# A change to a kernel

A Trainium2 kernel in raw Bass. Each change is traced through the code before it is run; then its result is given, and at the end why.

## The inputs

From the reference program:

~~~python
D_MODEL = 1024
BATCH = 1
SEQ = 512
DEPTH = 1
N_HEADS = 16
HEAD_DIM = 64
N_KV = 4
HPG = N_HEADS // N_KV
ATTN_DIM = N_HEADS * HEAD_DIM
KV_DIM = N_KV * HEAD_DIM
CMP_BLOCK = 32
CMP_STRIDE = 16
CMP_HIDDEN = 256
SEL_BLOCK = 64
N_SEL = 16
WINDOW = 512
Q_BLOCK = 128
FORCE_BONUS = 1e4
LRU_WIDTH = 1024
LRU_BLOCKS = 16
LRU_BW = LRU_WIDTH // LRU_BLOCKS
CONV_W = 4
LRU_C = 8.0
D_FF = -(-8 * D_MODEL // 768) * 256
IN_DIM = ATTN_DIM + 6 * KV_DIM + 3 * N_HEADS + 2 * LRU_WIDTH + 2 * D_MODEL
EPS = 1e-6
DEPTH_2 = 2
GRID_W = 64
ROPE_THETA = 10000.0
NEG_INF = -1e30
N_GROUPS = 4
GROUP_WIDTH = D_MODEL // N_GROUPS
MIX_WIDTH = N_GROUPS * GROUP_WIDTH
D_FF_2 = 256 * ((8 * D_MODEL // 3 + 255) // 256)
NA_HEAD_DIM = 64
NA_HEADS = GROUP_WIDTH // NA_HEAD_DIM
NA_KH = 8
NA_KW = 16
MLA_HEADS = 4
MLA_V = GROUP_WIDTH // MLA_HEADS
MLA_NOPE = 64
MLA_ROPE = 32
MLA_Q_RANK = D_MODEL // 4
MLA_KV_RANK = D_MODEL // 8
DIFF_HEADS = 4
DIFF_V = GROUP_WIDTH // DIFF_HEADS
def setup_inputs(seed=0):
    out = dict(first_inputs(seed))
    for name, value in second_inputs(seed + 1).items():
        if name != "x":
            out[name + "_2"] = value
    return out
def setup_inputs(seed=0):
    import zlib
    import numpy as np
    out = dict(_drawn_inputs(seed))
    spreads = {}
    factors = {'norm1_g': 4.44,
     'q_norm_g': 8.0,
     'k_norm_g': 8.0,
     'cmp_pos_k': 8.0,
     'cmp_b1_k': 8.0,
     'cmp_b2_k': 8.0,
     'cmp_b1_v': 6.263,
     'cmp_b2_v': 3.48,
     'lru_ba': 8.0,
     'lru_bi': 8.0,
     'norm2_g': 3.509,
     'na_q_norm_2': 4.889,
     'na_k_norm_2': 4.862,
     'mla_q_lat_norm_2': 4.467,
     'mla_q_norm_2': 5.121,
     'mla_k_norm_2': 4.423,
     'diff_q_norm_2': 5.297,
     'diff_k_norm_2': 7.058,
     'diff_subln_2': 2.979,
     'gqa_q_norm_2': 6.218,
     'gqa_k_norm_2': 5.61,
     'ffn2_norm_2': 2.892,
     't5_bias_2': 3.555,
     'na_rpb_2': 4.652}
    for name, (base, spread) in spreads.items():
        noise = np.random.default_rng([zlib.crc32(name.encode()), seed]).standard_normal(out[name].shape)
        drawn = base * np.exp(spread * noise) if base else spread * noise
        out[name] = __import__('jax').numpy.asarray(drawn.astype(out[name].dtype))
    for name, factor in factors.items():
        out[name] = (out[name] * factor).astype(out[name].dtype)
    return out
~~~

## The kernel

This version passes the check below. Parts that the changes do not touch are left out, as marked.

~~~python
from contextlib import ExitStack
import math
import numpy as np
import concourse.bass as bass
from concourse import mybir
F32 = mybir.dt.float32
F32R = mybir.dt.float32r
ACT = mybir.ActivationFunctionType
ALU = mybir.AluOpType
AX = mybir.AxisListType
P = 128
T = 512
TB = T // P
D = 1024
KC = D // P
F = 2816
FC = F // P
EPS = 1e-6
RING = 4
AHEAD = 3
UNIT = KC * P
NH, NG, HPG, HD = 16, 4, 4, 64
ATT = NH * HD
KV = NG * HD
CMP_L, CMP_S, CMP_H = 32, 16, 256
# ... lines 26 to 34 left out
LAYERS = 2
# ... lines 36 to 43 left out
MD = MN + MR
BUCKETS, MAXDIST = 32, 128
# ... lines 46 to 48 left out
        self.sem, self.total, self.base = sem, 0, 0
    def up(self, times=1, by=1):
        self.total += times * by
        return self.sem, by
    def at(self, n):
        return self.sem, n + self.base
    def all(self):
        return self.sem, self.total
# ... lines 57 to 59 left out
    rows, at = {}, [0, 0]
    def add(t, name, n):
        rows[name] = (t, at[t])
# ... lines 63 to 100 left out
        for i, (rows, h0) in enumerate(chunks):
# ... lines 102 to 232 left out
        for loads in ([len(entry)] if isinstance(entry, list) else [1] * (2 * FC)):
# ... lines 234 to 237 left out
def load_weights(k, upto):
# ... lines 239 to 269 left out
def act_splits(k, act, n):
    while k.act_next <= min(n, k.units - 1):
        act_split(k, act, k.act_next)
        k.act_next += 1
def dve_splits(k, dve, n):
    while k.dve_next <= min(n, k.units - 1):
        dve_split(k, dve, k.dve_next)
        k.dve_next += 1
# ... lines 278 to 286 left out
        last = mm(out, whi, lo(kc), start=False, stop=stop and kc == kcs - 1)
    return last
def first_unit(k, pe, first):
    sem, total = first
# ... lines 291 to 294 left out
def handover(k, pe_waits=True):
# ... lines 296 to 300 left out
    def _(pe):
        pe.drain().then_inc(k.pe_finished.sem, 1)
        for other in ("scalar", "vector", "gpsimd") if pe_waits else ():
            pe.wait_ge(done[other], n)
    @k.block.scalar
    def _(act):
        act.drain().then_inc(k.act_finished.sem, 1)
        for other in ("tensor", "vector", "gpsimd"):
            act.wait_ge(done[other], n)
    @k.block.vector
    def _(dve):
        dve.drain().then_inc(k.dve_finished.sem, 1)
        for other in ("tensor", "scalar", "gpsimd"):
            dve.wait_ge(done[other], n)
    @k.block.gpsimd
    def _(pool):
        pool.drain().then_inc(k.pool_finished.sem, 1)
        for other in ("tensor", "scalar", "vector"):
            pool.wait_ge(done[other], n)
    stage(k)
def update(k, make, write, written, gain, units=0, close=None):
# ... lines 322 to 326 left out
    def _(pe):
        for j in range(KC):
            make(pe, j)
    squares, summed = k.sq_used.at(KC - 1), k.ssum_done.up()
    def sum_squares(pe):
        pe.wait_ge(*squares)
        nc.tensor.matmul(ssum[:, :], k.ones[:, :], k.sq[:, 0, :], start=True, stop=True).then_inc(*summed)
        if close:
            pe.wait_ge(*gained)
            nc.tensor.matmul(k.bank[5][:, :], k.ones[:, :], close[1][:, 0, :], start=True, stop=True)\
                .then_inc(*k.close_link.up())
    k.sum_squares, gained = sum_squares, k.gsq_used.at(KC - 1)
# ... lines 339 to 400 left out
def add_product(k, hi, lo, kcs, scale, ready):
    nc, n0, c0, per = k.nc, k.unit, k.chunk, len(kcs)
    sem, total = ready.all()
    def make(pe, j):
# ... lines 405 to 407 left out
        at = 0
# ... lines 409 to 415 left out
    def write(dve, j):
        dve.wait_ge(k.units_done.sem, n0 + (j + 1) * per)
        nc.vector.scalar_tensor_tensor(out=k.xT[:, j, :], in0=k.bank[(c0 + j) % 4][:, :], scalar=scale,
                                       in1=k.xT[:, j, :], op0=ALU.mult, op1=ALU.add).then_inc(k.acc_read.sem, 1)
    k.chunk += KC
    return make, write, lambda j: (k.acc_read.sem, c0 + j + 1)
def ffn(k, scale, gain, closed=None, close=None, out=None):
    nc = k.nc
    stage(k)
    with ExitStack() as mem:
        def sb(name, shape, dt=F32):
            return mem.enter_context(nc.sbuf_tensor(k.name(name), shape, dt))
        uhi, ulo = sb("uhi", [P, FC, T], F32R), sb("ulo", [P, FC, T], F32R)
        gate, up, th = sb("gate", [P, 2, T]), sb("up", [P, 2, T]), sb("th", [P, 2, T])
        n0, c0, loops = k.unit, k.chunk, FC // 2
        bank = [k.bank[(c0 + u) % 4] for u in range(4)]
# ... lines 432 to 462 left out
        def _(dve):
# ... lines 464 to 488 left out
            if closed is not None:
                root = k.sq[:, 1, :]
                dve.wait_ge(*k.close_root.all())
                nc.vector.reciprocal(root, root).then_inc(*k.close_root.up())
                dve.wait_ge(*k.close_root.all())
                for j in range(KC):
                    nc.vector.scalar_tensor_tensor(out=k.xT[:, j, :], in0=k.xT[:, j, :], scalar=closed[:, j:j + 1],
                                                   in1=root, op0=ALU.mult, op1=ALU.mult).then_inc(*k.x_new.up())
                dve.wait_ge(*k.x_new.all())
# ... lines 498 to 505 left out
        handover(k, pe_waits=False)
def project(k, chunks, into, heads, norms=None):
# ... lines 508 to 511 left out
    bank = lambda c: k.bank[(c0 + c) % 4]
# ... lines 513 to 521 left out
    def _(pe):
        inputs = first_unit(k, pe, k.h_lo.all())
        for c in range(n + 1):
            if c < n:
                rows = chunks[c]["rows"]
                pe.wait_ge(k.lo_split.sem, n0 + c + 1)
                if c0 + c >= 4:
                    pe.wait_ge(k.acc_read.sem, c0 + c - 3)
                products(k, bank(c)[0:rows, :], (n0 + c) % RING, KC, rows, 0, lambda j: k.hhi[:, j, :],
# ... lines 531 to 536 stand in the diff
                if i == 0:
                    pe.wait_ge(*k.stage_ready)
                pe.wait_ge(*k.sq_ready.at(i + 1))
                nc.tensor.matmul(k.bank[4][0:heads, :], into[0:rows, chunks[c - 1]["norm"], :], k.sq[0:rows, i % 2, :],
                                 start=i == 0, stop=i == len(normed) - 1).then_inc(*k.sq_used.up())
# ... lines 542 to 555 left out
    def _(act):
        for c in range(n + 1):
            act_splits(k, act, n0 + min(c, n - 1) + AHEAD)
            if c < n:
                ch = chunks[c]
                if "norm" in ch:
                    i = normed.index(c)
                    act.wait_ge(k.acc_read.sem, c0 + c + 1)
                    if i >= 2:
                        act.wait_ge(*k.sq_used.at(i - 1))
                    nc.scalar.activation(k.sq[0:ch["rows"], i % 2, :], ch["dest"], ACT.Square)\
                        .then_inc(*k.sq_ready.up())
                if "blocks" in ch:
                    for h, (both, hi, _) in enumerate(ch["blocks"]):
                        act.wait_ge(*k.both_ready.at(2 * blocked.index(c) + h + 1))
                        nc.scalar.copy(hi, both).then_inc(*k.dup_hi.up())
# ... lines 572 to 578 left out
            if c == scaled:
                act.wait_ge(*k.sq_used.at(len(normed)))
                nc.scalar.activation(rn[0:heads, :], k.bank[4][0:heads, :], ACT.Sqrt, bias=k.eps[0:heads, 0:1])\
                    .then_inc(*k.std_ready.up())
                act.wait_ge(*k.rn_ready.at(1))
                nc.scalar.copy(rhi[0:heads, :], rn[0:heads, :]).then_inc(*k.rn_split.up())
            for i in beside(c):
                if "reorder" in items[i]:
                    act.wait_ge(*k.xn_done.at(i + 1))
                    nc.scalar.copy(*items[i]["reorder"]).then_inc(*k.reordered.up())
    @k.block.vector
    def _(dve):
        dve.wait_ge(*k.rinv_ready.all())
# ... lines 592 to 605 left out
        def low(c):
            for h, (both, hi, lo) in enumerate(chunks[c]["blocks"]):
                dve.wait_ge(*k.dup_hi.at(2 * blocked.index(c) + h + 1))
                nc.vector.tensor_tensor(lo, both, hi.bitcast(F32), ALU.subtract).then_inc(*k.dup_lo.up())
        for c in range(n + 1):
            dve_splits(k, dve, n0 + min(c, n - 1) + AHEAD)
            if c < n:
# ... lines 613 to 615 left out
                if c in turned and turned.index(c) >= 2:
                    dve.wait_ge(k.tiles_turned.sem, int(turn_end[turned.index(c) - 1]))
# ... lines 618 to 623 stand in the diff
                add_positions(c)
            if c == scaled:
                dve.wait_ge(*k.std_ready.at(1))
                nc.vector.reciprocal(rn[0:heads, :], rn[0:heads, :]).then_inc(*k.rn_ready.up())
                dve.wait_ge(*k.rn_split.at(1))
                nc.vector.tensor_tensor(rlo[0:heads, :], rn[0:heads, :], rhi[0:heads, :].bitcast(F32), ALU.subtract)\
                    .then_inc(*k.rn_ready.up())
            for i in beside(c):
                dve.wait_ge(*k.spread_done.at(i + 1))
                nc.vector.scalar_tensor_tensor(out=items[i]["out"], in0=items[i]["src"], scalar=items[i]["gain"],
                                               in1=k.bank[5 - i % 2][:, :], op0=ALU.mult, op1=ALU.mult)\
# ... lines 635 to 640 stand in the diff
        last = k.nc.tensor.matmul(k.bank[5 - i % 2][0:item["rows"], :], back[0:heads, item["norm"], 0:item["rows"]],
                                  part[0:heads, :], start=part is rhi, stop=part is rlo)
    last.then_inc(*k.spread_done.up())
def turn_tiles(k, pe, chunk):
    for b in range(0, len(chunk["turn"]), 4):
# ... lines 646 to 649 left out
        for e, src in enumerate(chunk["turn"][b:b + 4]):
            rows = chunk["turn_rows"]
            last = k.nc.tensor.transpose(k.bank[6 + j % 2][:, e * P:e * P + rows[1] - rows[0]], src,
                                         k.ident[rows[0]:rows[1], rows[0]:rows[1]])
        last.then_inc(k.tiles_turned.sem, 1)
def copy_tiles(k, act, chunk):
    for b in range(0, len(chunk["turn"]), 4):
# ... lines 657 to 660 left out
        src = k.bank[6 + j % 2][:, :].rearrange("p (e c) -> p e c", e=4)[:, :, 0:width]
        if "heads" in chunk:
            src = src.rearrange("p e (h d) -> p e h d", h=chunk["heads"])
        k.nc.scalar.copy(chunk["tiles"][:, b:b + 4], src).then_inc(k.tiles_copied.sem, 1)
def head_scales(k, rn, rhi, rlo, heads):
# ... lines 666 to 668 left out
    def _(act):
        act.wait_ge(*used)
        nc.scalar.activation(rn[0:heads, :], k.bank[4][0:heads, :], ACT.Sqrt, bias=k.eps[0:heads, 0:1])\
            .then_inc(*k.std_ready.up())
    ready = k.std_ready.all()
    @k.block.vector
    def _(dve):
        dve.wait_ge(*ready)
        nc.vector.reciprocal(rn[0:heads, :], rn[0:heads, :]).then_inc(*k.rn_ready.up())
    inverted = k.rn_ready.all()
    @k.block.scalar
    def _(act):
        act.wait_ge(*inverted)
        nc.scalar.copy(rhi[0:heads, :], rn[0:heads, :]).then_inc(*k.rn_split.up())
    high = k.rn_split.all()
    @k.block.vector
    def _(dve):
        dve.wait_ge(*high)
        nc.vector.tensor_tensor(rlo[0:heads, :], rn[0:heads, :], rhi[0:heads, :].bitcast(F32), ALU.subtract)\
            .then_inc(*k.rn_ready.up())
# ... lines 689 to 710 left out
                nc.tensor.matmul(k.bank[7][0:it["rows"], :], it["rope"][0][0:it["rows"], 0:it["rows"]],
                                 tmp[0:it["rows"], r % 2, :], start=True, stop=True).then_inc(*k.rot_done.up())
    @k.block.scalar
    def _(act):
        for i in range(n):
            it = items[i]
            if "split" in it:
                act.wait_ge(*k.xn_done.at(i + 1))
                nc.scalar.copy(it["split"][0], it["out"]).then_inc(*k.lat_hi.up())
# ... lines 720 to 743 left out
                last = nc.vector.scalar_tensor_tensor(out=part, in0=it["src"][a:b], scalar=it["gain"][a:b],
                                                      in1=k.bank[5 - i % 2][a:b, :], op0=ALU.mult, op1=ALU.mult)
# ... lines 746 to 756 left out
    def _(pool):
        for r, i in enumerate(ropes):
            rows = items[i]["rows"]
            pool.wait_ge(*k.xn_done.at(i + 1))
            if r >= 1:
                pool.wait_ge(*k.rope_out.at(r))
            nc.gpsimd.tensor_tensor(tmp[0:rows, 3, :], tmp[0:rows, r % 2, :], items[i]["rope"][1][0:rows, :], ALU.mult)\
                .then_inc(*k.rope_cos.up())
def attention(k, groups, mem, builds=(), bias_ready=None, ready=None, splits=None):
    nc = k.nc
    stage(k)
    sb = lambda name, shape: mem.enter_context(nc.sbuf_tensor(k.name(name), shape, F32))
    prob, probT = sb("prob", [P, 2, T]), sb("probT", [P, 3, T])
    low, scale = sb("low", [P, 8]), sb("scale", [P, 4, TB])
# ... lines 771 to 839 left out
    def _(dve):
        def finish(g):
            r = scale[:, g % 4, :]
            dve.wait_ge(*k.pv_done.at(TB * (g + 1)))
            nc.vector.reciprocal(r, mixed(g)[:, :, HD]).then_inc(*k.scale_ready.up())
# ... lines 845 to 857 left out
        for t in range(n + late):
            if t < n:
# ... lines 860 to 862 left out
                col, bias = low[:, t % 8:t % 8 + 1], steps[t]["bias"]
# ... lines 864 to 879 left out
    def _(pool):
        for a, g in enumerate(adds):
            pool.wait_ge(*k.o_read.at(g + 1))
            if a >= 1:
                pool.wait_ge(*k.o_added.at(a))
            out = groups[g]["out"]
            nc.gpsimd.tensor_tensor(out, out, part[:, a % 2, :].rearrange("p (t d) -> p t d", t=TB), ALU.add)\
                .then_inc(*k.o_added.up())
def gelu_steps(k, z, zz, act_ready, dve_ready, z_ready):
    nc = k.nc
    def on_act(act, use):
        act.wait_ge(*z_ready(use))
        nc.scalar.activation(zz(use), z(use), ACT.Square).then_inc(*act_ready.up())
    def on_act_tanh(act, use):
        act.wait_ge(*dve_ready.at(2 * use + 2))
        nc.scalar.activation(zz(use), zz(use), ACT.Tanh, scale=math.sqrt(2.0 / math.pi)).then_inc(*act_ready.up())
# ... lines 896 to 900 left out
    def on_dve_end(dve, use, link):
        dve.wait_ge(*act_ready.at(2 * use + 2))
        nc.vector.tensor_scalar(zz(use), zz(use), 0.5, 0.5, ALU.mult, ALU.add).then_inc(*link.up())
# ... lines 904 to 958 stand in the diff
def first_block(k, w):
    nc = k.nc
    with ExitStack() as block_mem:
        def sb(name, shape, dt=F32, mem=block_mem, side=None):
            return mem.enter_context(nc.sbuf_tensor(k.name(name), shape, dt, side=side))
        with ExitStack() as att_mem:
            def asb(name, shape, dt=F32):
                return sb(name, shape, dt, att_mem)
            kT = asb("kT", [P, 4, T])
            vals = [asb(f"vals{b}", [P, TB, NG, HD + 1]) for b in range(2)]
            gates = asb("gates", [P, TB, 3 * NH])
            kcmp, vcmp = asb("kcmp", [P, NG, 32]), asb("vcmp", [P, NG, HPG * HD])
            otok = asb("otok", [P, TB, ATT])
            q_mem = att_mem.enter_context(ExitStack())
            with ExitStack() as scale_mem:
                ssb = lambda name, shape, dt=F32: sb(name, shape, dt, scale_mem, "right")
                back = ssb("back1", [NORM1_HEADS, 12, P], F32R)
# ... lines 976 to 984 stand in the diff
                        compress(k, w, mem, dhi, dlo, kcmp, vcmp, gates)
                        handover(k)
                q = sb("q", [P, NH, T], F32, q_mem)
                cmp_mem = ExitStack()
                bias, mask = sb("cmpbias", [P, TB, NH * 32], F32, cmp_mem), sb("cmpmask", [P, TB, 32], F32, cmp_mem)
                @k.block.gpsimd
                def _(pool):
                    pool.dma_start(bias[:, :, :], k.consts["cmpbias"]).then_inc(*k.stage_landed.up(by=16))
                    pool.dma_start(mask[:, :, :], k.consts["cmpmask"]).then_inc(*k.stage_landed.up(by=16))
                first_norms(k, otok, q, kT, back, scales)
                handover(k)
            with cmp_mem as mem:
                compressed_attention(k, mem, q, kcmp, vcmp, gates, otok, bias, mask)
# ... lines 998 to 1010 left out
def first_projection(k, mem, otok, kT, vals, gates, dhi, dlo, back, scales):
    nc = k.nc
    sb = lambda name, shape: mem.enter_context(nc.sbuf_tensor(k.name(name), shape, F32))
    into, tmp, both = sb("into1", [P, 12, NORM1_HEADS]), sb("proj", [P, 2, T]), sb("both", [P, 2, CMP_S, 32])
    @k.block.gpsimd
    def _(pool):
        for b in range(2):
            pool.memset(vals[b][:, :, :, HD], 1.0).then_inc(*k.q_zero.up())
        pool.dma_start(into[:, :, :], k.consts["into1"]).then_inc(*k.stage_landed.up(by=16))
        pool.dma_start(back[:, :, :], k.consts["back1"].bitcast(F32R)).then_inc(*k.stage_landed.up(by=16))
# ... lines 1021 to 1023 left out
    def _(dve):
        for b in range(2):
            for e in range(2):
                nc.vector.tensor_copy(swapped[64 * e:64 * e + 64, b, :], pos[b][64 - 64 * e:P - 64 * e, 0:16])\
                    .then_inc(*k.small_ready.up())
        dve.wait_ge(*k.small_ready.all())
# ... lines 1030 to 1036 left out
        chunks.append(dict(rows=P, dest=raw_queries(otok, c), norm=c))
# ... lines 1038 to 1043 left out
    chunks.append(dict(rows=3 * NH, dest=tmp[0:3 * NH, 0, :], turn_rows=(0, 3 * NH),
                       turn=[tmp[0:3 * NH, 0, i * P:(i + 1) * P] for i in range(TB)], tiles=gates[:, :, :]))
    project(k, chunks, into, NORM1_HEADS)
    head_scales(k, *scales, NORM1_HEADS)
def first_norms(k, otok, q, kT, back, scales):
    nc = k.nc
    gain = k.std[:, 0:1]
    @k.block.gpsimd
    def _(pool):
        for c in range(0, NH, HPG):
            r = 64 * (1 - c // HPG % 2)
            pool.memset(q[r:r + HD, c:c + HPG, :], 0.0).then_inc(*k.q_zero.up())
    @k.block.vector
    def _(dve):
        nc.vector.tensor_scalar(gain, vector(k, "q_norm_g")[:, 0:1], -HD ** -0.5, None, ALU.mult)\
            .then_inc(*k.small_ready.up())
        dve.wait_ge(*k.small_ready.all())
# ... lines 1061 to 1063 left out
        items.append(dict(norm=c, rows=P, src=raw_queries(otok, c), out=None, parts=halves, gain=gain))
    items += [dict(norm=KC + c, rows=P, src=kT[:, c, :], out=kT[:, c, :],
                   gain=vector(k, "k_norm_g", 1 + c // 2)[:, 0:1]) for c in range(4)]
    normalize(k, items, back, *scales[1:], NORM1_HEADS)
def causal_attention(k, mem, q, kT, vals, gates, otok):
    nc = k.nc
    sb = lambda name, shape: mem.enter_context(nc.sbuf_tensor(k.name(name), shape, F32))
    dist, bias = sb("dist", [P, T]), sb("bias", [P, 2, T])
    @k.block.gpsimd
    def _(pool):
        pool.dma_start(dist[:, :], k.consts["dist"]).then_inc(*k.stage_landed.up(by=16))
        pool.wait_ge(*k.stage_landed.all())
# ... lines 1076 to 1092 left out
    def _(pe):
        for c in range(KC):
            if c >= 4:
                pe.wait_ge(*k.side_lo.at(c - 3))
            for b in range(TB):
                last = nc.tensor.transpose(k.bank[c % 4][:, b * P:(b + 1) * P], tok[:, b, c * P:(c + 1) * P],
                                           k.ident[:, :])
            last.then_inc(*k.side_turned.up())
    @k.block.scalar
    def _(act):
        for c in range(KC):
            act.wait_ge(*k.side_turned.at(c + 1))
            nc.scalar.copy(hi[:, c, :], k.bank[c % 4][:, :]).then_inc(*k.side_hi.up())
    @k.block.vector
    def _(dve):
        for c in range(KC):
            dve.wait_ge(*k.side_hi.at(c + 1))
            nc.vector.tensor_tensor(lo[:, c, :], k.bank[c % 4][:, :], hi[:, c, :].bitcast(F32), ALU.subtract)\
                .then_inc(*k.side_lo.up())
def spread(ap, n, at=None):
# ... lines 1113 to 1117 left out
    sb = lambda name, shape, dt=F32: mem.enter_context(nc.sbuf_tensor(k.name(name), shape, dt))
# ... lines 1119 to 1239 left out
    sb = lambda name, shape: mem.enter_context(nc.sbuf_tensor(k.name(name), shape, F32))
# ... lines 1241 to 1318 left out
def recurrence(k, w, lhi, llo):
    nc = k.nc
    with ExitStack() as mem:
        sb = lambda name, shape, dt=F32: mem.enter_context(nc.sbuf_tensor(k.name(name), shape, dt))
# ... lines 1323 to 1326 left out
        half, sp, e = sb("half", [P, 2, KC]), sb("sp", [P, 7, KC]), sb("sse", [P, KC])
        lam, cw, cb = vector(k, "lru_lambda"), vector(k, "conv_w"), vector(k, "conv_b")
        n0, c0 = k.unit, k.chunk
        bank = lambda c, e: k.bank[(c0 + 2 * c + e) % 4]
        @k.block.gpsimd
        def _(pool):
            pool.memset(wg[:, :, :, :], 0.0).then_inc(*k.wg_zero.up())
            pool.wait_ge(*k.wg_zero.all())
            for g, name in enumerate(("lru_wa", "lru_wi")):
                src = w[name][0].rearrange("(c h) i j -> h i c j", h=2)
                for h in range(2):
                    pool.dma_start(wg[64 * h:64 * h + 64, g, :, 64 * h:64 * h + 64], src[h])\
                        .then_inc(*k.stage_landed.up(by=16))
# ... lines 1340 to 1471 left out
        sb = lambda name, shape, dt=F32: mem.enter_context(nc.sbuf_tensor(k.name(name), shape, dt))
# ... lines 1473 to 1475 left out
        bank = lambda e: k.bank[(c0 + e) % 4]
        @k.block.tensor
        def _(pe):
            for j in range(KC):
                for e, (hi, lo) in enumerate(sides):
                    n = 4 * j + e
                    pe.wait_ge(k.lo_split.sem, n0 + n + 1)
                    pe.wait_ge(k.acc_read.sem, c0 + n - 3)
                    products(k, bank(e)[:, :], (n0 + n) % RING, KC, P, 0, lambda c: hi[:, c, :],
                             lambda c: lo[:, c, :]).then_inc(k.units_done.sem, 1)
# ... lines 1486 to 1520 left out
        handover(k, pe_waits=False)
def mix(k, w, l):
    nc = k.nc
    stage(k)
    with ExitStack() as out_mem:
        def sb(name, shape, dt=F32, mem=out_mem, side=None):
            return mem.enter_context(nc.sbuf_tensor(k.name(name), shape, dt, side=side))
        with ExitStack() as qk, ExitStack() as kr_mem:
# ... lines 1529 to 1533 left out
            lam, gain = qsb("lam", [P, P + 8]), qsb("gain", [P, 4])
            with ExitStack() as mem:
# ... lines 1536 to 1554 left out
                def _(dve):
                    for i, (name, dim) in enumerate((("na_q_norm_2", 64), ("diff_q_norm_2", 32), ("gqa_q_norm_2", 64),
                                                     ("mla_q_norm_2", MD))):
                        nc.vector.tensor_scalar(gain[:, i:i + 1], vector(k, name, l)[:, 0:1], -float(dim) ** -0.5, None,
                                                ALU.mult).then_inc(*k.small_ready.up())
                    dve.wait_ge(*k.small_ready.all())
# ... lines 1561 to 1597 left out
                with ExitStack() as tm:
# ... lines 1599 to 1601 left out
                    items = [dict(norm=11 + c, rows=P, src=raw[:, 6 + c, :], out=raw[:, 6 + c, :],
                                  gain=vector(k, *lat[c])[:, 0:1], split=(k.hhi[:, c, :], k.hlo[:, c, :]))
# ... lines 1604 to 1624 left out
        handover(k, pe_waits=False)
def mixers(k, mem, l, near, latent, diff, shared, parted, lam, ytok):
    nc = k.nc
    (qA, kA, vA), (qB, kB, vB), (qC, kC, vC), (qD, kD, vD) = near, latent, diff, shared
    bias = mem.enter_context(nc.sbuf_tensor(k.name("nabias"), [P, 4, 3, 256], F32))
    t5, wide, mask = bias_views(k, ytok)
# ... lines 1631 to 1650 left out
    def _(pool):
        pool.wait_ge(*loaded)
        for h in range(4):
            for o in range(3):
                nc.gpsimd.tensor_tensor(bias[:, h, o, :].rearrange("p (r j) -> p r j", j=32),
                                        wide[:, h, :, 16 - 8 * o:48 - 8 * o],
                                        mask[:, o, :].rearrange("p (r j) -> p r j", j=32), ALU.add)\
                    .then_inc(*k.na_ready.up())
# ... lines 1659 to 1661 left out
    def _(pool):
        pool.wait_ge(*na_ready)
        for s in range(2):
            pool.wait_ge(*k.qk_done.at(ends[2 + s]))
            if s:
                pool.wait_ge(*k.slot_zeroed.at(s))
            r = 64 * (1 - s)
            pool.memset(k.hhi[r:r + 64, 4 * s:4 * s + 4, :].bitcast(F32), 0.0).then_inc(*k.slot_zeroed.up())
        pool.wait_ge(*k.slot_zeroed.at(2))
# ... lines 1671 to 1735 left out
        groups.append(dict(steps=[dict(pairs=[(q[:, u * P:(u + 1) * P], key) for q, key in
                                              ((qhi, khi), (qhi, klo), (qlo, khi))], width=T, bias=None,
                                       values=[vB[:, t, h, :] for t in range(TB)]) for u in range(TB)],
                           out=ytok[:, :, GW + h * 64:GW + h * 64 + 64], add=False, factor=None))
    for h in range(4):
        heads = []
        for u in range(TB):
# ... lines 1743 to 1745 left out
            heads.append(dict(pairs=three(slice(u * P, (u + 1) * P), *slot[h % 2][0:2], keys), width=256,
                              bias=bias[:, h, {0: 0, 3: 2}.get(cb, 1), :],
                              values=[vA[:, 2 * cb + e, h, :] for e in range(2)]))
        groups.append(dict(steps=heads, out=ytok[:, :, h * 64:h * 64 + 64], add=False, factor=None))
# ... lines 1750 to 1756 left out
    for h in range(4):
        for m in range(2):
            q, key = slot[h % 2][2 * m:2 * m + 2]
            groups.append(dict(steps=[dict(pairs=[(q[:, u * P:(u + 1) * P], key)], width=T,
                                           bias=t5[:, h, u * P:u * P + T],
# ... lines 1762 to 1764 left out
    attention(k, groups, mem, bias_ready=(4 * TB, na_ready), ready=ready, splits=splits)
# ... lines 1766 to 1771 left out
    def _(dve):
        for i in range(2):
            a, b = lam[:, 64 * i:64 * i + 32], lam[:, 64 * i + 32:64 * i + 64]
            nc.vector.tensor_tensor_reduce(out=a, in0=a, in1=b, scale=1.0, scalar=0.0, op0=ALU.mult, op1=ALU.add,
                                           accum_out=s(i)).then_inc(*k.lam_dot.up())
    dots = k.lam_dot.all()
    @k.block.scalar
    def _(act):
        act.wait_ge(*dots)
        nc.scalar.activation(s(2, 2), s(0, 2), ACT.Exp).then_inc(*k.lam_exp.up())
    done = k.lam_exp.all()
    @k.block.vector
    def _(dve):
        dve.wait_ge(*done)
        nc.vector.tensor_tensor(s(4), s(3), s(2), ALU.subtract).then_inc(*k.lam_dot.up())
        dve.wait_ge(*k.lam_dot.all())
        nc.vector.tensor_scalar(s(5), s(4), -lambda_init(l), None, ALU.add)
# ... lines 1789 to 1791 left out
def load_biases(k, pool, l):
    r = lambda a: a.bitcast(F32R)
    t5 = k.hlo[:, 0:7, :].rearrange("p c t -> p (c t)").rearrange("p (h t) -> p h t", h=4)
# ... lines 1795 to 1798 left out
def latent_heads(k, w, l, kr, qB, kB, vB, gain):
    nc = k.nc
    with ExitStack() as mem:
        sb = lambda name, shape, dt=F32: mem.enter_context(nc.sbuf_tensor(k.name(name), shape, dt))
        qraw, vt, sq = sb("qraw", [P, 4, T]), sb("vt", [P, 4, T]), k.sq
# ... lines 1804 to 1808 left out
        bank = lambda c: k.bank[(c0 + c) % 4]
        heads = [qraw[0:MD, h, :] for h in range(4)] + [kB[0:MD, h, :] for h in range(4)]
        @k.block.gpsimd
        def _(pool):
            pool.dma_start(into[:, :, :], k.consts["intom"]).then_inc(*k.stage_landed.up(by=16))
            pool.dma_start(back[:, :, :], k.consts["backm"].bitcast(F32R)).then_inc(*k.stage_landed.up(by=16))
            for tile, name in ((cos, "mlacos"), (sin, "mlasin"), (rot, "mlarot")):
                pool.dma_start(tile[:, :], k.consts[name]).then_inc(*k.stage_landed.up(by=16))
        k.stage_ready = k.stage_landed.all()
        @k.block.gpsimd
        def _(pool):
            pool.wait_ge(*k.stage_ready)
            load_biases(k, pool, l)
# ... lines 1822 to 1872 left out
        items += [dict(norm=4 + h, rows=MD, src=kB[0:MD, h, :], out=kB[0:MD, h, :],
                       gain=vector(k, "mla_k_norm_2", l)[0:MD, 0:1], rope=rope) for h in range(4)]
        normalize(k, items, back, *scales[1:], 8, tmp)
        @k.block.gpsimd
        def _(pool):
            pool.wait_ge(*k.stage_landed.all())
        handover(k)
def group_norms(k, l, ytok, yhi, ylo):
    nc = k.nc
    stage(k)
    with ExitStack() as mem:
        sb = lambda name, shape: mem.enter_context(nc.sbuf_tensor(k.name(name), shape, F32))
        sq, ms, yf = sb("ysq", [P, 2, D]), sb("yms", [P, TB, 8]), sb("yf", [P, 2, T])
# ... lines 1886 to 1946 left out
def finish(k, make, write, written, gain, tiles, out):
# ... lines 1948 to 1952 left out
    bank = lambda j: k.bank[5 + j % 3][:, :]
# ... lines 1954 to 1989 left out
    def _(act):
# ... lines 1991 to 2003 left out
        for j in (6, 7):
            act.wait_ge(*k.x_turned.at(j + 1))
            for b in range(TB):
                last = nc.scalar.activation(tiles[j][:, b * P:(b + 1) * P], bank(j)[:, b * P:(b + 1) * P], ACT.Identity,
                                            scale=root[:, b:b + 1])
            last.then_inc(*k.out_act.up())
            act.wait_ge(*k.out_act.at(j - 5))
            act.dma_start(columns(out, j), blocks(tiles[j])).then_inc(k.x_stored, 16)
    @k.block.vector
    def _(dve):
        def turned(j):
            dve.wait_ge(*k.x_turned.at(j + 1))
# ... lines 2016 to 2021 left out
        dve.wait_ge(*k.std_ready.at(1))
        nc.vector.reciprocal(root[:, :], root[:, :]).then_inc(*k.root_ready.up())
# ... lines 2024 to 2029 left out
    def _(sp):
        for j in (0, 4, 1, 2, 5, 3):
            sp.wait_ge(*(k.out_dve.at(j + 1) if j < 4 else k.out_pool.at(j - 3)))
            sp.dma_start(columns(out, j), blocks(tiles[j])).then_inc(k.x_stored, 16)
        sp.wait_ge(k.x_stored, 16 * KC)
# ... lines 2035 to 2046 left out
def build(nc, w, consts, out):
    with ExitStack() as ctx:
        sb = lambda n, shape, dt=F32: ctx.enter_context(nc.sbuf_tensor(n, shape, dt))
        sem = lambda n: ctx.enter_context(nc.semaphore(n))
        k = Kernel()
        k.nc, k.consts = nc, consts
        k.signals = [Signal(sem(n)) for n in SIGNALS]
        (k.hi_split, k.lo_split, k.units_done, k.acc_read, k.pe_finished, k.act_finished, k.dve_finished,
         k.pool_finished, k.x_new, k.x_turned, k.x_copied, k.h_hi, k.h_lo, k.sq_ready, k.sq_used, k.ssum_done, k.std_ready,
         k.rinv_ready, k.tanh_ready, k.silu_ready, k.u_ready, k.u_hi, k.u_lo, k.vec_zeroed, k.vec_turned, k.vec_ready,
         k.t5_done, k.t5_ready, k.stage_landed, k.both_ready, k.dup_hi, k.dup_lo, k.gathered, k.tiles_turned, k.tiles_copied,
         k.rn_ready, k.rn_split, k.xn_done, k.spread_done, k.rope_cos, k.rot_done, k.rope_sin, k.rope_out, k.reordered, k.lat_hi,
         k.lat_lo, k.lat_done, k.kr_copied, k.small_ready, k.q_zero, k.na_ready, k.qk_done, k.exp_done, k.p_turned, k.pt_copied, k.pv_done,
# ... lines 2060 to 2064 left out
         k.merge_tanh, k.merge_sum, k.parted, k.part_hi, k.latent_split, k.offsets_landed, k.slot_zeroed, k.padded, k.keys_split, k.y_sq, k.y_sums, k.y_ms, k.y_root, k.y_link, k.y_normed, k.yf_ready, k.lam_dot,
         k.lam_exp) = k.signals
        def signal(n):
# ... lines 2068 to 2073 stand in the diff
        k.unit = k.chunk = k.act_next = k.dve_next = k.phase = k.turns = k.copies = k.names = 0
        def name(n):
            k.names += 1
            return f"{n}_{k.names}"
# ... lines 2078 to 2085 stand in the diff
        k.raw = sb("raw", [P, RING, UNIT])
        k.whi, k.wlo = sb("whi", [P, RING, UNIT], F32R), sb("wlo", [P, RING, UNIT], F32R)
        k.rinv, k.std, k.sq = sb("rinv", [P, T]), sb("std", [P, T]), sb("sq", [P, 2, T])
        k.ident, k.ones, k.mean64 = sb("ident", [P, P]), sb("ones", [P, P]), sb("mean64", [P, P])
        k.vec, k.eps = sb("vec", [P, 2, P]), sb("eps", [P, 1])
        k.root, both = sb("root", [P, TB]), sb("both_gains", [P, KC])
        k.t5_dram, k.na_dram = nc.dram_tensor("t5_by_distance", [4, 1024], F32).ap(), \
            nc.dram_tensor("na_by_offset", [LAYERS * 60 + 1, 64], F32).ap()
# ... lines 2094 to 2109 stand in the diff
        def _(dve):
            nc.vector.tensor_tensor(both[:, :], vector(k, "final_norm_2")[:, 0:KC],
                                    vector(k, "ffn1_norm_2", KC)[:, 0:KC], ALU.mult).then_inc(*k.small_ready.up())
        ffn(k, 0.5, vector(k, "mix_norm_2"))
        mix(k, w, 0)
        ffn(k, 0.5, both, close=vector(k, "final_norm_2"))
# ... lines 2116 to 2128 stand in the diff
        flat = src.rearrange(" ".join("abcd"[:len(src.shape)]) + " -> (" + " ".join("abcd"[:len(src.shape)]) + ")")
        total = flat.shape[0]
        if n in REPEATED:
            size = REPEATED[n]
            rows = total // size
            loads.append((k.vecrows[at:at + rows, t, :].rearrange("r (a b) -> r a b", b=size),
                          bass.AP(src.tensor, src.offset, [[size, rows], [0, P // size], [1, size]])))
        elif n in PARTIAL:
            size = PARTIAL[n]
            rows = total // size
            loads.append((k.vecrows[at:at + rows, t, 0:size], bass.AP(src.tensor, src.offset, [[size, rows], [1, size]])))
# ... lines 2140 to 2171 stand in the diff
mla_q_lat_norm_2 mla_w_uq_2 mla_kv_lat_norm_2 mla_w_ukv_2 mla_q_norm_2 mla_k_norm_2 mla_beta_2 diff_q_norm_2
diff_k_norm_2 diff_lambda_2 diff_subln_2 gqa_q_norm_2 gqa_k_norm_2 gqa_beta_2 w_out_2 ffn2_norm_2 ffn2_w_gate_2
ffn2_w_up_2 ffn2_w_down_2 final_norm_2 t5_bias_2""".split()
def kernel(**inputs):
# ... lines 2176 to 2180 left out
    arrays, w, consts = {}, {}, {}
    for group, values in ((w, {n: inputs[n] for n in _INS}), (consts, constants())):
        for name, value in values.items():
# ... lines 2184 to 2186 left out
            group[name] = nc.dram_tensor(dram, a.shape, _mybir.dt.from_np(a.dtype), kind="ExternalInput").ap()
# ... lines 2188 to 2191 left out
~~~

## The check

Each version is built for the chip and then run in the instruction-level simulator with its race detector on. The run must end, and the outputs must be finite and agree with the reference within bounds. A version can fail by a data race, a semaphore race, a deadlock, NaN or inf, wrong values, a read of memory that it has not written, or a refusal by the build. The simulator fills memory that was never written with NaN and refuses most reads of bytes that still belong to an earlier tile.

## Change 1, to the kernel above

~~~diff
--- before.py
+++ after.py
@@ -531,6 +531,8 @@
                          lambda j: k.hlo[:, j, :], before=None if c else inputs).then_inc(k.units_done.sem, 1)
             if c == 0 and k.sum_squares:
                 k.sum_squares(pe)
+            if c in k.pe_behind:
+                k.pe_behind[c](pe)
             if c - 1 in normed:
                 i = normed.index(c - 1)
                 rows = chunks[c - 1]["rows"]
@@ -618,6 +620,8 @@
                 dve.wait_ge(k.units_done.sem, n0 + c + 1)
                 nc.vector.tensor_tensor(chunks[c]["dest"], bank(c)[0:rows, :], k.rinv[0:rows, :], ALU.mult)\
                     .then_inc(k.acc_read.sem, 1)
+            if c in k.dve_behind:
+                k.dve_behind[c](dve)
             if c - 1 in blocked:
                 low(c - 1)
             if c in blocked:
@@ -635,6 +639,7 @@
                     .then_inc(*k.xn_done.up())
     k.unit += n
     k.chunk += n
+    k.pe_behind, k.dve_behind = {}, {}
     k.sum_squares = None
 def spread_scale(k, item, i, back, rhi, rlo, heads):
     for part in (rhi, rlo):
@@ -904,55 +909,134 @@
         dve.wait_ge(*link.all())
         return nc.vector.tensor_tensor(zz(use), zz(use), z(use), ALU.mult)
     return on_act, on_act_tanh, on_dve, on_dve_end
-def load_x(k, xtok):
+def load_x(k, w, xtok, start):
     nc = k.nc
     plan_landings(k, k.plan)
+    rows, gain = start
+    group = lambda i: slice(2 * i * P, 2 * (i + 1) * P)
+    @k.block.vector
+    def _(dve):
+        nc.vector.memset(k.eps[:, :], EPS)
+        nc.vector.memset(k.vecrows[:, :, :], 0.0).then_inc(*k.vec_zeroed.up())
+        nc.vector.memset(k.rpbpad[:, :], 0.0).then_inc(*k.small_ready.up())
+    @k.block.scalar
+    def _(act):
+        act.dma_start(k.ident[:, :], k.consts["ident"]).then_inc(*k.start_landed.up(by=16))
+        act.dma_start(rows[:, :], bass.AP(w["norm1_g"].tensor, w["norm1_g"].offset, [[P, KC], [1, P]]))\
+            .then_inc(*k.start_landed.up(by=16))
+        act.dma_start(k.ones[:, :], k.consts["ones"]).then_inc(*k.ones_landed.up(by=16))
+    def load_group(i):
+        @k.block.sync
+        def _(sp):
+            sp.dma_start(xtok[:, :, group(i)], w["x"][0].rearrange("(b p) c -> p b c", p=P)[:, :, group(i)])\
+                .then_inc(k.x_landed[i], 16)
+    for i in range(TB):
+        load_group(i)
+        if i == 1:
+            load_weights(k, 1)
+    load_weights(k, RING)
     @k.block.tensor
     def _(pe):
+        pe.wait_ge(*k.start_landed.all())
+        nc.tensor.transpose(k.bank[0][:, 0:KC], rows[:, :], k.ident[0:KC, 0:KC]).then_inc(*k.gain_turned.up())
+        for j in range(KC):
+            if j % 2 == 0:
+                pe.wait_ge(k.x_landed[j // 2], 16)
+            if j >= 4:
+                pe.wait_ge(*k.x_new.at(j - 3))
+            for b in range(TB):
+                last = nc.tensor.transpose(k.bank[4 + j % 4][:, b * P:(b + 1) * P], xtok[:, b, j * P:(j + 1) * P],
+                                           k.ident[:, :])
+            last.then_inc(*k.x_turned.up())
+    @k.block.scalar
+    def _(act):
+        act.wait_ge(*k.gain_ready.at(1))
+        for j in range(KC):
+            if j % 2:
+                act.wait_ge(*k.x_turned.at(j + 1))
+                act.wait_ge(*k.x_new.at(j))
+                nc.scalar.copy(k.xT[:, j, :], k.bank[4 + j % 4][:, :]).then_inc(*k.x_new.up())
+            act.wait_ge(*k.x_new.at(j + 1))
+            nc.scalar.activation(k.hhi[:, j, :], k.xT[:, j, :], ACT.Identity, scale=gain[:, j:j + 1])\
+                .then_inc(*k.h_hi.up())
+            if j == 3:
+                act_splits(k, act, 0)
+        act_splits(k, act, AHEAD - 1)
+        for j in range(KC):
+            act.wait_ge(*k.x_new.at(j + 1))
+            if j >= 2:
+                act.wait_ge(*k.sq_used.at(j - 1))
+            nc.scalar.activation(k.sq[:, min(j, 1), :], k.xT[:, j, :], ACT.Square).then_inc(*k.sq_ready.up())
+        act.wait_ge(*k.ssum_done.at(1))
+        nc.scalar.activation(k.std[:, :], k.bank[4][:, :], ACT.Sqrt, bias=k.eps[:, 0:1], scale=1.0 / D)\
+            .then_inc(*k.std_ready.up())
+    @k.block.vector
+    def _(dve):
+        dve.wait_ge(*k.gain_turned.at(1))
+        nc.vector.tensor_copy(gain[:, :], k.bank[0][:, 0:KC]).then_inc(*k.gain_ready.up())
+        dve.wait_ge(*k.gain_ready.at(1))
+        for j in range(KC):
+            if j % 2 == 0:
+                dve.wait_ge(*k.x_turned.at(j + 1))
+                if j:
+                    dve.wait_ge(*k.x_new.at(j))
+                nc.vector.tensor_copy(k.xT[:, j, :], k.bank[4 + j % 4][:, :]).then_inc(*k.x_new.up())
+            dve.wait_ge(*k.h_hi.at(j + 1))
+            nc.vector.scalar_tensor_tensor(out=k.hlo[:, j, :], in0=k.xT[:, j, :], scalar=gain[:, j:j + 1],
+                                           in1=k.hhi[:, j, :].bitcast(F32), op0=ALU.mult, op1=ALU.subtract)\
+                .then_inc(*k.h_lo.up())
+            if j == 3:
+                dve_splits(k, dve, 0)
+        dve_splits(k, dve, AHEAD - 1)
+        for j in range(1, KC):
+            dve.wait_ge(*k.sq_ready.at(j + 1))
+            if j >= 2:
+                dve.wait_ge(*k.sq_used.at(j - 1))
+            nc.vector.tensor_tensor(k.sq[:, 0, :], k.sq[:, 0, :], k.sq[:, 1, :], ALU.add).then_inc(*k.sq_used.up())
+    squares, summed = k.sq_used.at(KC - 1), k.ssum_done.up()
+    def sum_squares(pe):
+        pe.wait_ge(*squares)
+        pe.wait_ge(k.ones_landed.sem, 16)
+        nc.tensor.matmul(k.bank[4][:, :], k.ones[:, :], k.sq[:, 0, :], start=True, stop=True).then_inc(*summed)
+    k.sum_squares = sum_squares
+def turn_tables(k):
+    nc = k.nc
+    def vectors(pe):
         pe.wait_ge(k.vec_landed, k.vec_loads)
         pe.wait_ge(k.vec_zeroed.sem, 1)
         for t in range(2):
             nc.tensor.transpose(k.bank[6 + t][:, 0:P], k.vecrows[:, t, :], k.ident[:, :])\
                 .then_inc(*k.vec_turned.up())
+    def t5(pe):
         for e in range(2):
-            nc.tensor.matmul(k.bank[4 + e][0:4, :], k.t5[0:BUCKETS, :], k.onehot[0:BUCKETS, e * T:(e + 1) * T],
+            nc.tensor.matmul(k.bank[5 + e][0:4, :], k.t5[0:BUCKETS, :], k.onehot[0:BUCKETS, e * T:(e + 1) * T],
                              start=True, stop=True).then_inc(*k.t5_done.up())
+    def t5_rows(dve):
+        for e in range(2):
+            dve.wait_ge(k.t5_done.sem, e + 1)
+            nc.vector.tensor_scalar(k.t5row[0:4, e * T:(e + 1) * T], k.bank[5 + e][0:4, :], -1.0, None, ALU.mult)\
+                .then_inc(*k.t5_ready.up())
+    k.pe_behind = {1: k.sum_squares, 2: vectors, 4: t5}
+    k.dve_behind = {6: t5_rows}
+    k.sum_squares = None
     @k.block.vector
     def _(dve):
+        dve.wait_ge(*k.std_ready.all())
+        nc.vector.reciprocal(k.rinv[:, :], k.std[:, :]).then_inc(*k.rinv_ready.up())
+        dve.wait_ge(k.vec_landed, k.vec_loads)
+        dve.wait_ge(*k.small_ready.at(1))
+        nc.vector.tensor_scalar(k.rpbpad[0:LAYERS * 60, 16:47], k.rpb[:, :], -1.0, None, ALU.mult)\
+            .then_inc(*k.small_ready.up())
         for t in range(2):
             dve.wait_ge(*k.vec_turned.at(t + 1))
             nc.vector.tensor_copy(k.vec[:, t, :], k.bank[6 + t][:, 0:P]).then_inc(*k.vec_ready.up())
-        for e in range(2):
-            dve.wait_ge(*k.t5_done.at(e + 1))
-            nc.vector.tensor_scalar(k.t5row[0:4, e * T:(e + 1) * T], k.bank[4 + e][0:4, :], -1.0, None, ALU.mult)\
-                .then_inc(*k.t5_ready.up())
-    t5_ready = k.t5_ready.all()
-    handover(k)
+        dve.wait_ge(*k.vec_ready.at(2))
     @k.block.gpsimd
     def _(pool):
-        pool.wait_ge(*t5_ready)
+        pool.wait_ge(*k.small_ready.at(2))
+        pool.dma_start(k.na_dram, k.rpbpad[:, :]).then_inc(k.tables_out, 16)
+        pool.wait_ge(k.t5_ready.sem, 2)
         pool.dma_start(k.t5_dram, k.t5row[0:4, :]).then_inc(k.tables_out, 16)
-    def make(pe, j):
-        if j == 0:
-            pe.wait_ge(k.x_landed, 16 * TB)
-        if j >= 4:
-            pe.wait_ge(*k.x_new.at(j - 3))
-        for b in range(TB):
-            last = nc.tensor.transpose(k.bank[j % 4][:, b * P:(b + 1) * P], xtok[:, b, j * P:(j + 1) * P],
-                                       k.ident[:, :])
-        last.then_inc(*k.x_turned.up())
-    def write(dve, j):
-        dve.wait_ge(*k.x_turned.at(j + 1))
-        nc.vector.tensor_copy(k.xT[:, j, :], k.bank[j % 4][:, :]).then_inc(*k.x_new.up())
-    update(k, make, write, lambda j: k.x_new.at(j + 1), vector(k, "norm1_g"))
-    @k.block.tensor
-    def _(pe):
-        k.sum_squares(pe)
-    k.sum_squares = None
-    @k.block.gpsimd
-    def _(pool):
-        pool.wait_ge(k.tables_out, 32)
-    handover(k)
 def vector(k, name, row=0):
     t, at = k.rows[name]
     return k.vec[:, t, at + row:P]
@@ -976,9 +1060,21 @@
                 scales = ssb("rn1", [NORM1_HEADS, T]), ssb("rhi1", [NORM1_HEADS, T], F32R), \
                     ssb("rlo1", [NORM1_HEADS, T], F32R)
                 with ExitStack() as dup_mem:
-                    dhi = [sb(f"dhi{b}", [P, CMP_S, 32, NG], F32R, dup_mem) for b in range(2)]
-                    dlo = [sb(f"dlo{b}", [P, CMP_S, 32, NG], F32R, dup_mem) for b in range(2)]
+                    dhi, dlo = [], []
+                    for b in range(2):
+                        if b:
+                            with ExitStack() as x_mem:
+                                xtok = sb("xtok", [P, TB, D], F32, x_mem)
+                        dhi.append(sb(f"dhi{b}", [P, CMP_S, 32, NG], F32R, dup_mem))
+                        dlo.append(sb(f"dlo{b}", [P, CMP_S, 32, NG], F32R, dup_mem))
                     with ExitStack() as mem:
+                        small = lambda name, shape: sb(name, shape, F32, mem)
+                        k.vecrows, k.t5 = small("vecrows", [P, 2, P]), small("t5", [BUCKETS, 4])
+                        k.onehot, k.t5row = small("onehot", [BUCKETS, 1024]), small("t5row", [4, 1024])
+                        k.rpb, k.rpbpad = small("rpb", [LAYERS * 60, 31]), small("rpbpad", [LAYERS * 60 + 1, 64])
+                        load_x(k, w, xtok, (small("gainrows", [KC, P]), small("gain1", [P, KC])))
+                        load_tables(k, w)
+                        turn_tables(k)
                         first_projection(k, mem, otok, kT, vals, gates, dhi, dlo, back, scales)
                         handover(k)
                     with ExitStack() as mem:
@@ -2068,6 +2164,8 @@
             k.signals.append(Signal(sem(n)))
             return k.signals[-1]
         k.into_landed = signal("into_landed")
+        k.start_landed, k.ones_landed = signal("start_landed"), signal("ones_landed")
+        k.gain_turned, k.gain_ready = signal("gain_turned"), signal("gain_ready")
         k.close_link, k.close_var, k.close_root = (signal(n) for n in ("close_link", "close_var", "close_root"))
         k.gsq_ready, k.gsq_used, k.root_ready = (signal(n) for n in ("gsq_ready", "gsq_used", "root_ready"))
         k.out_dve, k.out_act, k.out_pool = (signal(n) for n in ("out_dve", "out_act", "out_pool"))
@@ -2078,8 +2176,8 @@
         k.name = name
         k.raw_landed = [sem(f"raw_landed{i}") for i in range(RING)]
         k.stacked, k.slot_loads = [sem(f"stacked{i}") for i in range(2)], [0, 0]
-        k.x_landed, k.vec_landed, k.tables_out, k.x_stored = (sem(n) for n in ("x_landed", "vec_landed", "tables_out",
-                                                                               "x_stored"))
+        k.x_landed = [sem(f"x_landed{i}") for i in range(TB)]
+        k.vec_landed, k.tables_out, k.x_stored = (sem(n) for n in ("vec_landed", "tables_out", "x_stored"))
         k.bank = [ctx.enter_context(nc.psum_tensor(f"bank{i}", [P, T], F32)) for i in range(8)]
         k.xT = sb("xT", [P, KC, T])
         k.hhi, k.hlo = sb("hhi", [P, KC, T], F32R), sb("hlo", [P, KC, T], F32R)
@@ -2094,16 +2192,7 @@
         k.block = ctx.enter_context(nc.Block())
         k.plan = plan_weights(k, w)
         k.rows, _ = vector_rows()
-        with ExitStack() as mem:
-            k.vecrows = mem.enter_context(nc.sbuf_tensor("vecrows", [P, 2, P], F32))
-            k.t5 = mem.enter_context(nc.sbuf_tensor("t5", [BUCKETS, 4], F32))
-            k.onehot = mem.enter_context(nc.sbuf_tensor("onehot", [BUCKETS, 1024], F32))
-            k.t5row = mem.enter_context(nc.sbuf_tensor("t5row", [4, 1024], F32))
-            rpb = mem.enter_context(nc.sbuf_tensor("rpb", [LAYERS * 60, 31], F32))
-            pad = mem.enter_context(nc.sbuf_tensor("rpbpad", [LAYERS * 60 + 1, 64], F32))
-            xtok = mem.enter_context(nc.sbuf_tensor("xtok", [P, TB, D], F32))
-            load_tables(k, w, rpb, pad, xtok)
-            load_x(k, xtok)
+        k.pe_behind, k.dve_behind = {}, {}
         first_block(k, w)
         ffn(k, 1.0, vector(k, "ffn1_norm_2"))
         @k.block.vector
@@ -2116,13 +2205,8 @@
         ffn(k, 0.5, vector(k, "mix_norm_2", KC), closed=vector(k, "final_norm_2"))
         mix(k, w, 1)
         ffn(k, 0.5, None, close=vector(k, "final_norm_2", KC), out=out)
-def load_tables(k, w, rpb, pad, xtok):
-    nc = k.nc
-    @k.block.vector
-    def _(dve):
-        nc.vector.memset(k.vecrows[:, :, :], 0.0).then_inc(*k.vec_zeroed.up())
-        nc.vector.memset(pad[:, :], 0.0).then_inc(*k.small_ready.up())
-        nc.vector.memset(k.eps[:, :], EPS)
+def load_tables(k, w):
+    nc = k.nc
     loads = []
     for n, (t, at) in k.rows.items():
         src = w[n]
@@ -2140,32 +2224,16 @@
         else:
             rows = total // P
             loads.append((k.vecrows[at:at + rows, t, :], bass.AP(src.tensor, src.offset, [[P, rows], [1, P]])))
-    for tile, n in ((k.ident, "ident"), (k.ones, "ones"), (k.mean64, "mean64"), (k.onehot, "onehot")):
+    for tile, n in ((k.mean64, "mean64"), (k.onehot, "onehot")):
         loads.append((tile[:, :], k.consts[n]))
     loads.append((k.t5[:, :], w["t5_bias_2"]))
-    loads.append((rpb[:, :], w["na_rpb_2"].rearrange("l h a b -> (l h a) b")))
+    loads.append((k.rpb[:, :], w["na_rpb_2"].rearrange("l h a b -> (l h a) b")))
     k.vec_loads = 16 * len(loads)
-    @k.block.scalar
-    def _(act):
-        act.wait_ge(*k.vec_zeroed.at(1))
-        for dst, src in loads[0::2]:
-            act.dma_start(dst, src).then_inc(k.vec_landed, 16)
     @k.block.sync
     def _(sp):
-        for b in range(TB):
-            sp.dma_start(xtok[:, b, :], w["x"][0, b * P:(b + 1) * P, :]).then_inc(k.x_landed, 16)
         sp.wait_ge(*k.vec_zeroed.at(1))
-        for dst, src in loads[1::2]:
+        for dst, src in loads:
             sp.dma_start(dst, src).then_inc(k.vec_landed, 16)
-    @k.block.vector
-    def _(dve):
-        dve.wait_ge(k.vec_landed, k.vec_loads)
-        dve.wait_ge(*k.small_ready.at(1))
-        nc.vector.tensor_scalar(pad[0:LAYERS * 60, 16:47], rpb[:, :], -1.0, None, ALU.mult).then_inc(*k.small_ready.up())
-    @k.block.gpsimd
-    def _(pool):
-        pool.wait_ge(*k.small_ready.at(2))
-        pool.dma_start(k.na_dram, pad[:, :]).then_inc(k.tables_out, 16)
 _INS = """x norm1_g w_in q_norm_g k_norm_g cmp_pos_k cmp_w1_k cmp_b1_k cmp_w2_k cmp_b2_k cmp_pos_v cmp_w1_v cmp_b1_v
 cmp_w2_v cmp_b2_v conv_w conv_b lru_wa lru_ba lru_wi lru_bi lru_lambda w_o_attn w_o_lru w_out norm2_g w_gate w_up w_down
 ffn1_norm_2 ffn1_w_gate_2 ffn1_w_up_2 ffn1_w_down_2 mix_norm_2 w_in_2 na_q_norm_2 na_k_norm_2 na_rpb_2 na_beta_2
~~~

### Trace

1. The hunks in order.
- `project` PE and DVE loops: run `k.pe_behind[c]` and `k.dve_behind[c]`; both are emptied at the end.
- `load_x`: rewritten. Loads `ident`, `rows`, `ones`, x in four column groups and the weights; turns x through banks 4–7 and the gain through bank 0; fills `xT`, `hhi`, `hlo`, `sq`, `std`.
- `turn_tables`: new. Banks 6, 7 (vectors) and 5, 6 (t5); `rinv`, `rpbpad`, `vec`, `t5row`; Pool writes `na_dram` and `t5_dram`. The two handovers and `pool.wait_ge(k.tables_out, 32)` go.
- `first_block`: `xtok` lies under `dhi1`/`dlo1`; small tiles move into `mem`.
- `build`: four signals, `x_landed` as a list, empty behind-dicts.
- `load_tables`: all loads on sync; memsets moved to `load_x`.

2. Start of `load_x`. PE waits `start_landed.all()` = 32, the full count of the `ident` and `rows` DMAs. The transpose [8,128] → bank 0 [128,8] is copied by DVE to `gain`, then `gain_ready` 1. ACT and DVE both wait for 1. `eps` and `vecrows` are memset by DVE first. Bank 0 is next written by `project` chunk 0 (if `k.chunk` = 0), after `first_unit` is given `h_lo.all()`; DVE's low parts follow its bank 0 copy and its own `gain_ready` wait. Closed.

3. The x loop. j=0: group 0 landed (16), bank 4, DVE copies, `x_new` 1. j=1: bank 5, ACT waits `x_turned` 2 and `x_new` 1, copies, `x_new` 2. j=4: PE waits `x_new` 1 before bank 4 again. j=7: PE waits `x_new` 4, bank 7. Two engines raise `x_new`, but each waits for the previous value, so no wait can be met by the wrong increment. `hhi[j]` needs `x_new` j+1, and `hlo[j]` needs `h_hi` j+1.

4. Squares. j=0 fills `sq[0]`, j=1 `sq[1]`; at j=2 ACT waits `sq_used` 1, the add that read `sq[1]`. j=7 waits 6. DVE's add at j=2 waits `sq_used` 1. The total is 7 = KC-1, what `sum_squares` waits for, beside `ones_landed` 16. Sound.

5. Do `xtok` and `dhi1`/`dlo1` collide? `xtok` is 4·1024·4 = 16384 B; `dhi1` + `dlo1` are 2·8192 B. Duplicates are written after projection products, which follow every transpose of x and `h_lo`. Ordered through `x_turned`, `x_new`, `h_lo`, `units_done`, `acc_read`.

6. Space. Resident six 16384 B tiles = 98304; `rinv`, `std`, `sq` 8192; three 512 B tables; `vec` 1024; small ones about 96: 109152. `kT` 8192, `vals` 8320, `gates` 768, `kcmp` 512, `vcmp` 4096, `otok` 16384: 147424. `back` 6144 and scales 6144: 159712. Duplicates 32768: 192480. New small tiles 1024+32+4096+4096+128+256+512+32 = 10176: 202656. `proj` 4096 and `both` 4096: 210848. `into1` is 48·NORM1_HEADS, 1152 B if 24: 212000, against 224−16 KiB, about 208 KiB. `swapped` adds 128 B if fp32. It fits narrowly on the printed sizes; NORM1_HEADS is left out.

7. DVE in `turn_tables`. It waits `std_ready`, which needs `sum_squares` on PE at c=1. PE gets to c=1 with units 0–2 split in `load_x` (`AHEAD - 1` = 2) and no `acc_read` wait below c=4. So `rinv` is reachable. DVE then waits `vec_turned` 1 and 2, given by `vectors` at PE c=2. PE must pass c=1 first. Does the norm block there hold it? If chunk 0 has a norm, PE at c=1 waits `sq_ready.at(1)`; that Square waits `acc_read` 1, which DVE gives only in `project`, behind `turn_tables`. That would be a ring. The printed norm chunks are `raw_queries`; the lines before them are left out, so the four block chunks (k and v, two each) may come first, making chunk 4 the first norm. Then this ring does not close; the next step takes that order.

8. Pool's order in the stream: `turn_tables` issues the `na_dram` DMA, then `pool.wait_ge(k.t5_ready.sem, 2)`, then the `t5_dram` DMA; only afterwards come `first_projection`'s memsets and `pool.dma_start(into[:, :, :], ...).then_inc(*k.stage_landed...)`. The sequencer holds the later DMA behind that wait. `t5_ready` is raised by `t5_rows`, run by DVE at c=6 after `dve.wait_ge(k.units_done.sem, n0 + c + 1)`, so after PE's products of chunk 6.

9. Who needs `into`? PE at its first norm: `if i == 0: pe.wait_ge(*k.stage_ready)`, with c = first norm chunk + 1. The assignment of `stage_ready` here is left out; `latent_heads` sets it to `stage_landed.all()`, and the matmul does read `into`, so it must cover that DMA. With first norm chunk 4, PE stops at c=5, before the products of chunk 6. DVE stops at c=6 on `units_done`, `t5_ready` stays 0, Pool never issues `into`, and `stage_landed` does not move. A closed ring. With first norm chunk 0, PE stops at c=1, also closed. Only a first norm at chunk 5 or later escapes.

10. Could turn chunks fill the gap? `turn_tiles` writes banks 6 and 7; `t5` leaves data in bank 6 from PE c=4 until DVE c=6. Turn chunks that early would overlay bank 6, so that order would bring a fault of its own.

11. The removed `tables_out` wait. No printed line now waits for it. `t5row` and `rpbpad` lie in `mem`, released after the handover; the Trainium skill gives the completion semaphore as the order for a DMA. `compress` may take those bytes over, and the two DRAM tables are evidently read later (those lines are left out). A likely second fault, later than the ring.

12. Weighing. The ring PE (`stage_ready`) → Pool (`t5_ready`) → DVE (`units_done`) → PE holds on every schedule for the plausible chunk orders and comes within the first projection. Any fault from the removed `tables_out` wait would come after it. Left-out lines on chunk order and `stage_ready` are the remaining doubt. A hang is forecast.

Verdict before the run: it deadlocks (chance of passing: 13 in 100).

### Result

The version deadlocked.

~~~text
DeadlockException: Deadlock detected!
simulate(): machine quiescent with 10 timeline(s) still parked — deadlock:
  Core 0: DVE waits for PE, PE waits for PL, PL waits for DVE.
  The program has branches, so an instruction said to be still to come may never run.
  Core 0: DVE is stuck at I-1092 (TensorTensor, kernel.py:621): units_done (Sem102) is 3 and must be >= 4. PE I-432 (Matmult, kernel.py:287) would add 1, but comes 25 instructions after I-406, where PE is stuck; 299 more instructions would add to it.
  Core 0: PE is stuck at I-406 (EventSemaphore, just before kernel.py:542): stage_landed (Sem128) is 0 and must be >= 32. PL I-304 (DMACopy, kernel.py:1115) would add 16, but comes 4 instructions after I-299, where PL is stuck; 36 more instructions would add to it.
  Core 0: PL is stuck at I-299 (DMACopy, kernel.py:1039): t5_ready (Sem127) is 0 and must be >= 2. DVE I-1126 (TensorScalarPtr, kernel.py:1017) would add 1, but comes 22 instructions after I-1092, where DVE is stuck; 1 more instruction would add to it.
  Core 0: SP is stuck at I-11388 (DMACopy, kernel.py:248): lo_split (Sem101) is 7 and must be >= 8. DVE I-1098 (TensorTensor, kernel.py:268) would add 1, but comes 3 instr
~~~

## Trying a fix

Steps 8 and 9 found this ring: DVE I-1092 lacks units_done 4, PE I-406 stage_landed 32, Pool I-299 t5_ready 2. Pool must issue `into` and `back` before the t5 wait; placing it after `project` clears that stream too. `tables_out` 32 there restores the wait of step 11. The SP line is cut.

~~~diff
--- before.py
+++ after.py
@@ -1036,6 +1036,4 @@
         pool.wait_ge(*k.small_ready.at(2))
         pool.dma_start(k.na_dram, k.rpbpad[:, :]).then_inc(k.tables_out, 16)
-        pool.wait_ge(k.t5_ready.sem, 2)
-        pool.dma_start(k.t5_dram, k.t5row[0:4, :]).then_inc(k.tables_out, 16)
 def vector(k, name, row=0):
     t, at = k.rows[name]
@@ -1142,4 +1140,9 @@
     project(k, chunks, into, NORM1_HEADS)
     head_scales(k, *scales, NORM1_HEADS)
+    @k.block.gpsimd
+    def _(pool):
+        pool.wait_ge(k.t5_ready.sem, 2)
+        pool.dma_start(k.t5_dram, k.t5row[0:4, :]).then_inc(k.tables_out, 16)
+        pool.wait_ge(k.tables_out, 32)
 def first_norms(k, otok, q, kT, back, scales):
     nc = k.nc
~~~

Pool reaches the `into` and `back` DMAs behind only `small_ready`, so PE and DVE can pass chunk 6 and raise `t5_ready`. Both table DMAs, 16 each, then land before the handover frees `t5row` and `rpbpad`. No SBUF is added. The hang may have hidden two faults in left-out lines: an early turn chunk on bank 6, or signal bases no longer renewed by the removed handovers. The raw counts in `turn_tables` make the second less likely. Chance of passing: 73 in 100.

The patched version passed the check.

The run confirms that the ring is gone; the patched version was not run on a chip. The patch cures the fault. The `t5_dram` store gives up its early place: it is now issued at the end of `first_projection`, where Pool also waits for both table DMAs to land. The `tables_out` wait was not tested alone, so step 11's fault is not proven. The forecast's two hidden faults were guesses over left-out lines; neither showed.

## Why change 1 failed

The rule, from the code and the message: Pool takes its waits in program order, so a DMA written after a wait is not issued until that wait is met. Before the change `t5_ready` was raised inside `load_x`, by work that needed nothing from `project` or from a later Pool DMA.

A chip would hang as well: the Trainium skill's DMA page places a DMA's semaphore wait on the issuing sequencer before dispatch.

The trace in hindsight. The forecast was right. Steps 8 and 9 decided it.

The chunk order was a guess over left-out lines. Step 7, "making chunk 4 the first norm": PE stopped after products 0, 1 and 2, so the first norm is chunk 1. Step 9, "PE stops at c=5" and "DVE stops at c=6": PE stopped at c = 2, and DVE at c = 3, wanting `units_done` 4.

Step 9's guess that `stage_ready` covers `into` is borne out by the 32.

Step 11's "likely second fault" was not shown: the first run hung before it, and the patched version adds the `tables_out` wait. Whether a left-out line waits for `tables_out` too is not shown. Step 10's fault over bank 6 did not show: the patched version changes no bank and no chunk order, and it passed.

To carry over. When a wait is added to an engine's queue, or the work that meets it is moved later, list the instructions behind that wait on that queue and check that none of them is needed, through other engines, before the awaited increment can come.
